# A change to a kernel

A Trainium2 kernel in raw Bass. Each change is traced through the code before it is run; then its result is given, and at the end why.

## The inputs

From the reference program:

~~~python
D_MODEL = 2048
BATCH = 1
SEQ = 512
DEPTH = 1
D_MIX = D_MODEL
WIDTH_A = D_MIX // 2
WIDTH_B = D_MIX - WIDTH_A
CHUNK = 128
HEADS_A = 8
DH_A = WIDTH_A // HEADS_A
HEADS_B = 16
DH_B = WIDTH_B // HEADS_B
Q_BLOCK = 128
EPS = 1e-6
SPLIT_SIZES = (WIDTH_A, WIDTH_A, WIDTH_A, WIDTH_B, WIDTH_B, WIDTH_B, WIDTH_B, HEADS_B)
D_IN = sum(SPLIT_SIZES)
DEPTH_2 = 2
GRID_W = 64
CTX_LEN = 256
GLA_HEADS = 4
GLA_DK = 256
GLA_DV = 256
GLA_KEY_W = GLA_HEADS * GLA_DK
GLA_VAL_W = GLA_HEADS * GLA_DV
GLA_GATE_RANK = 16
GLA_TAU = 16.0
GLA_CHUNK = 64
CONV_W = D_MODEL // 2
CONV_K = 3
POOL_W = D_MODEL
POOL_WINDOWS = (2, 4, 8, 16)
POOL_GROUP = POOL_W // len(POOL_WINDOWS)
E_SIZES = (GLA_KEY_W, GLA_VAL_W, GLA_GATE_RANK, GLA_GATE_RANK, GLA_KEY_W, GLA_VAL_W,
           CONV_W, CONV_W, CONV_W, CONV_W)
E_IN = sum(E_SIZES)
E_STATE_COLS = GLA_KEY_W + GLA_VAL_W + 2 * GLA_GATE_RANK
E_MIX = GLA_VAL_W + CONV_W
O_IN = 2 * POOL_W
LN_EPS = 1e-5
_drawn_inputs = setup_inputs
def setup_inputs(seed=0):
    out = dict(first_inputs(seed))
    for name, value in second_inputs(seed + 1).items():
        if name != "x":
            out[name + "_2"] = value
    return out
def setup_inputs(seed=0):
    import zlib
    import numpy as np
    out = dict(_drawn_inputs(seed))
    spreads = {}
    factors = {'b_ada': 4.917,
     'ln_v_b': 8.0,
     'ctx_2': 8.0,
     'c_ctx_2': 8.0,
     'b_ada_2': 6.424,
     'w_gate_f_2': 8.0,
     'b_gate_f_2': 8.0,
     'w_gate_b_2': 8.0,
     'b_gate_b_2': 8.0,
     'gla_norm_w_2': 47.913,
     'pool_scale_2': 46.305}
    for name, (base, spread) in spreads.items():
        noise = np.random.default_rng([zlib.crc32(name.encode()), seed]).standard_normal(out[name].shape)
        drawn = base * np.exp(spread * noise) if base else spread * noise
        out[name] = jnp.asarray(drawn.astype(out[name].dtype))
    for name, factor in factors.items():
        out[name] = (out[name] * factor).astype(out[name].dtype)
    return out
~~~

## The kernel

This version passes the check below. Parts that the changes do not touch are left out, as marked.

~~~python
import numpy as np
import concourse.bass as bass
from concourse import mybir
P = 128
D = 2048
S = 512
SC = 256
KT = D // P
GC = 512
NT = S // P
NTC = SC // P
EPS, LN_EPS = 1e-6, 1e-5
ALPHA = float(np.float32(4.0 ** 0.25))
TAU = 16.0
HEADS_A, HEADS_B, DH_B = 8, 16, 64
# ... lines 16 to 18 left out
RING = 4
RAW = 4
# ... lines 21 to 24 left out
    def add(name, w, col, n, mode, operand, kt=KT, tile0=0, tok=S, width=GC):
# ... lines 26 to 57 left out
    kc = 0
# ... lines 59 to 71 left out
GROUPS, FIRST, CHUNKS = plan()
DVE_EVAC = ("wo1", "wo2", "wo3", "xp", "pool")
N_START = 8
VEC = {}
# ... lines 76 to 86 left out
assert KT in [T_HEAD + sum(T_LEVEL[:n + 1]) for n in range(len(LEVELS))]
# ... lines 88 to 95 left out
def k_tile(g, t):
    return WO2_TILES[t] if g["name"] == "wo2" else g["tile0"] + t
def split_behind(n, t):
# ... lines 99 to 103 left out
    if g["name"] == "gt" and g["i"] == 3:
        return [(6, t)]
# ... lines 106 to 111 stand in the diff
    return KT * operand + (WO2_TILES.index(k) if operand == 4 else k) + 1
def early(n):
# ... lines 114 to 127 left out
AT_VA, AT_K, AT_V, AT_WST, AT_BS, AT_F, AT_FQ = 2048, 6144, 10240, 14336, 15360, 16384, 16896
AT_NEGF, AT_LOGIT, AT_PT, AT_OTOK, AT_QST, AT_KST = 2048, 3072, 4096, 5120, 14336, 15360
AT_XRES, AT_SQ, AT_RSTD, AT_SUM, AT_QSUM = 2048, 4096, 8192, 12544, 13568
AT_MR, AT_SHIFT, AT_MEAN, AT_MSQ = 6144, 6656, 7168, 7680
SHIFT_AT, SHIFTED_AT, SQUARED_AT, SCALED_AT = 3, 5, 9, 13
AT_CTOK, AT_KC, AT_VC, AT_RC, AT_WGC = 8704, 8704, 10752, 12800, 13056
AT_LAC, AT_TC, AT_STO = 0, 4096, 13056
# ... lines 135 to 141 left out
class Build:
    def __init__(self, nc, A, out):
# ... lines 144 to 147 left out
        self.op_hi = sb("op_hi", [P, KT, S], f32r)
        self.op_lo = sb("op_lo", [P, KT, S], f32r)
        self.Y = sb("Y", [P, KT, S])
        self.w_raw = sb("w_raw", [P, RAW, 2, GC])
        self.w_hi = sb("w_hi", [P, RING, GC], f32r)
        self.w_lo = sb("w_lo", [P, RING, GC], f32r)
# ... lines 154 to 163 left out
        self.ps = nc.alloc_psum_tensor("ps", [P, 8, GC], f32)
        c = self.const
        self.ident, self.ones = c[:, 0:P], c[:, P:2 * P]
# ... lines 167 to 173 left out
        self.c_sp = nc.dram_tensor("conv_spill", (P, 2 * GLA_HEADS, 4 * S), f32, kind="Internal").ap()
        self.sems = {}
        self.bank_free = [self.sem("even_banks_free"), self.sem("odd_banks_free")]
        self.w_in = [self.sem(f"weights_in_{i}") for i in range(RAW)]
# ... lines 178 to 180 left out
    def at(self, word, *shape):
        n = 1
        for k in shape:
            n *= k
        assert word + n <= ARENA, (word, shape)
        v = self.arena[:, word:word + n]
        if len(shape) == 2:
            v = v.rearrange("p (a b) -> p a b", a=shape[0])
        if len(shape) == 3:
            v = v.rearrange("p (a b c) -> p a b c", a=shape[0], b=shape[1])
        return v
    def sem(self, name):
        if name not in self.sems:
            self.sems[name] = self.nc.alloc_semaphore(name)
        return self.sems[name]
    def weight(self, g):
        name, _, part = g["w"].partition(".")
        w = self.A[name]
        w = w[0, int(part)] if part else w[0]
        return w.rearrange("(k p) n -> p k n", p=P)
# ... lines 201 to 214 left out
def sync_program(B, sp):
    A, sem, at = B.A, B.sem, B.at
# ... lines 217 to 220 left out
    for n in range(SLABS * KT):
# ... lines 222 to 226 left out
        if n == 3:
            sp.dma_start(at(AT_WS_RAW, HEADS_A, P), A["w_s"][0].rearrange("h t s -> t h s")).then_inc(sem("ws_in"), 16)
# ... lines 229 to 243 left out
    def weights(n, m, r=0):
        g = GROUPS[n]
        slot = (g["kc"] // 2 + m) % RAW
        if g["kc"] + 2 * m < 2 * RAW:
# ... lines 248 to 253 stand in the diff
                     B.weight(g)[:, tiles, g["col"]:g["col"] + g["width"]]).then_inc(B.w_in[slot], 16)
    def modulation(n, m):
        part, o = GROUPS[n]["part"], ordinal(n)
        if part is None or GROUPS[n]["name"] == "f":
# ... lines 258 to 265 left out
        sp.dma_start(B.a_raw[:, m % 2, :, :], src[:, 2 * m:2 * m + 2, c:c + GC]).then_inc(B.a_in[m % 2], 16)
    def stream(n, middle=None):
# ... lines 268 to 274 stand in the diff
            return
        for m in range(pairs):
            weights(n, m)
            if GROUPS[n]["name"] in ("ek", "xp") and n in (FIRST["ek"], FIRST["xp"] + 1) and m < 4:
                sp.wait_ge(sem("scaled"), 4 * (n != FIRST["ek"]) + m + 1)
# ... lines 280 to 285 stand in the diff
                if before:
                    modulation(n - 1, 7)
# ... lines 288 to 290 left out
    def residual(n):
        i = GROUPS[n]["i"]
        if i == 0:
            if GROUPS[n]["name"] == "wo2":
                sp.wait_ge(sem("conv_done"), 8)
            sp.wait_ge(sem("spilled"), {"wo1": 16, "wo2": 80, "wo3": 144}[GROUPS[n]["name"]])
            sp.wait_ge(B.bank_free[(n - 1) % 2], (n - 1) // 2 + 1)
        else:
            sp.wait_ge(B.bank_free[(n - 1) % 2], (n - 1) // 2 + 1)
        sp.dma_start(at(AT_XRES, 4, S), B.x_sp[:, 4 * i:4 * i + 4, :]).then_inc(sem("residual_in"), 16)
    def attention_turn(r, k):
# ... lines 302 to 307 left out
        for m in range(KT // 2):
            slot = (g["kc"] // 2 + m) % RAW
            sp.wait_ge(sem("lo_done"), r * 16 + (g["kc"] + 2 * m - 2 * RAW + 2))
# ... lines 311 to 327 left out
    def beside_store(k, i):
        sp.wait_ge(sem("beside_left"), i * 8 + (4 * k + 8))
        rows = B.c_sp[:, 2 * i + k, :] if isinstance(i, int) else \
            B.c_sp[:, bass.ds(i * 2 + k, 1), :].rearrange("p o w -> p (o w)")
        sp.dma_start(rows, B.a_raw[:, :, :, :].rearrange("p a b c -> p (a b c)")).then_inc(sem("beside_stored"), 16)
    def head_turn(i):
        g = GROUPS[FIRST["beside"]]
        for m in range(KT):
            slot = (g["kc"] // 2 + m) % RAW
            sp.wait_ge(sem("lo_done"), i * 32 + (g["kc"] + 2 * m - 2 * RAW + 2))
            col = g["col"] + m // 8 * GC
            cols = slice(col, col + GC) if isinstance(i, int) else bass.ds(i * 2 * GC + col, GC)
# ... lines 340 to 373 left out
    for n, name in enumerate(names):
# ... lines 375 to 388 left out
        stream(n, middles.get(n))
        if name == "f":
            sp.wait_ge(sem("op_tile"), KT)
# ... lines 392 to 394 left out
        if name == "q" and g["i"] == 0:
            sp.wait_ge(sem("f_summed"), 1)
            sp.dma_start(B.f_sp, B.arena[96:112, AT_F:AT_F + S]).then_inc(sem("f_spilled"), 16)
            sp.wait_ge(sem("f_spilled"), 16)
# ... lines 399 to 405 stand in the diff
        if name == "cr":
            sp.wait_ge(sem("gates_cleared"), 1)
            gate_weights(B, sp, at(AT_WGC, 2, 1024), slice(0, 1024), sem("ctx_gates_in"))
    for j in range(4):
        sp.wait_ge(sem("out_rows"), j + 1)
        cols = slice(j * GC, (j + 1) * GC)
        sp.dma_start(B.out[0].rearrange("(t p) d -> p t d", p=P)[:, :, cols], at(AT_OUT, NT, D)[:, :, cols])\
            .then_inc(sem("out_done"), 16)
    sp.wait_ge(sem("out_done"), 64)
def gate_weights(B, sp, dst, cols, signal):
    for d, (w, b) in enumerate((("w_gate_f_2", "b_gate_f_2"), ("w_gate_b_2", "b_gate_b_2"))):
        sp.dma_start(dst[16 * d:16 * d + 16, d, :], B.A[w][0][:, cols]).then_inc(signal, 16)
        sp.dma_start(dst[32:33, d, :], B.A[b][0:1, cols]).then_inc(signal, 16)
N_ROW_LOADS = 12
LAG = 3
def pool_program(B, pool):
    nc, sem, at = B.nc, B.sem, B.at
    pool.wait_ge(sem("acc_step"), 6)
    for b in range(4 * SLABS):
        g, kt = va_block(b)
        if b >= RAW:
            pool.wait_ge(sem("va_used"), b - RAW + 1)
# ... lines 428 to 433 stand in the diff
    nc.gpsimd.drain()
    nc.gpsimd.memset(B.arena[32:33, AT_RC:AT_RC + SC], 1.0)
# ... lines 436 to 443 left out
def row_loads(B, act):
    A, sem = B.A, B.sem
    rows = B.Y[:, 15, :].rearrange("p (r c) -> p r c", c=P)
    loads = 0
    def vector(name, src):
        nonlocal loads
        k, n = VEC[name], src.shape[0]
        while n:
            r, q = divmod(k, P)
            m = min(n, P - q)
            act.dma_start(rows[q:q + m, r, :], src[0:m, :]).then_inc(sem("rows_in"), 16)
# ... lines 455 to 472 left out
def scalar_program(B, act):
    nc, sem, at, ps, Y = B.nc, B.sem, B.at, B.ps, B.Y
    ACT = mybir.ActivationFunctionType
    f32 = mybir.dt.float32
    Act = nc.scalar.activation
    def high_tile(c, width):
# ... lines 479 to 481 left out
        if c >= RING:
            act.wait_ge(sem("w_used"), c - RING + 1)
        Act(B.w_hi[:, c % RING, 0:width], B.w_raw[:, raw, c % 2, 0:width], ACT.Copy).then_inc(sem("hi_done"), 1)
    def step(n, t):
        c, k, width = GROUPS[n]["kc"], GROUPS[n]["kt"], GROUPS[n]["width"]
        after = GROUPS[n + 1]["width"] if n + 1 < len(GROUPS) else 0
# ... lines 488 to 491 left out
    def ahead(n):
        c, k, width = GROUPS[n]["kc"], GROUPS[n]["kt"], GROUPS[n]["width"]
        after = GROUPS[n + 1]["width"] if n + 1 < len(GROUPS) else 0
        if k == KT and after == width and not early(n) and not split_behind(n, 0) \
                and GROUPS[n]["name"] not in ("wo1", "ck", "cv", "wo2", "wo3"):
            with act.Fori(0, 2) as r:
                for t in range(c + 4, c + 12):
                    raw = t // 2 % RAW
                    if t % 2 == 0:
                        act.wait_ge(B.w_in[raw], r * 16 + 16 * (t // (2 * RAW) + 1))
                    act.wait_ge(sem("w_used"), r * 8 + (t - RING + 1))
                    Act(B.w_hi[:, t % RING, 0:width], B.w_raw[:, raw, t % 2, 0:width],
                        ACT.Copy).then_inc(sem("hi_done"), 1)
        else:
            for t in range(early(n), k):
# ... lines 507 to 512 stand in the diff
        g = GROUPS[n]
        for operand, k in split_behind(n, t):
# ... lines 515 to 522 left out
            if g["name"] == "pool" and t == 0:
                act.wait_ge(B.bank_free[(n - 1) % 2], (n - 1) // 2 + 1)
            high_operand(k)
    def high_operand(k):
        Act(B.op_hi[:, k, :], Y[:, k, :], ACT.Copy).then_inc(sem("op_high"), 1)
# ... lines 528 to 535 left out
            high_tile(GROUPS[n]["kc"] + 4 + t, GC)
# ... lines 537 to 542 left out
    def split_hi(operand, src, tok=S, tiles=KT, ready=None):
        if operand:
            last = max(x["kc"] + x["kt"] for x in GROUPS if x["operand"] == operand - 1)
            act.wait_ge(sem("w_used"), last)
        for t in range(tiles):
            Act(B.op_hi[:, t, 0:tok], src(t), ACT.Copy).then_inc(sem("op_high"), 1)
# ... lines 549 to 552 left out
        act.wait_ge(sem("part_taken"), ordinal(last_host))
        act.wait_ge(sem("ctx_turned"), k // 2 * 2 + 2)
        if k >= 4:
            act.wait_ge(sem("op_tile"), KT * 2 + k - 3)
        act.wait_ge(sem("w_used"), GROUPS[FIRST["wo1"] + 3]["kc"] + k + 1)
        x = at(TMP, 4, S)[:, k % 4, 0:SC]
        Act(x, context_slot(ps, k), ACT.Identity, scale=B.mod[:, 160 + k:161 + k], bias=B.mod[:, 144 + k:145 + k])\
            .then_inc(sem("modulated"), 1)
        nc.scalar.drain()
        Act(B.op_hi[:, k, 0:SC], x, ACT.Copy).then_inc(sem("op_high"), 1)
    def from_mod(operand, tok=S, m=None):
# ... lines 564 to 572 left out
                act.wait_ge(sem("squares_summed"), j - 1)
# ... lines 574 to 579 left out
        Act(r, r, ACT.Exp, scale=-0.5).then_inc(sem("deviation"), 1)
# ... lines 581 to 590 left out
    def context_beside(n, t):
# ... lines 592 to 596 left out
        pair = lambda d, half: at(AT_TC + 2048 * d + 1024 * half, 2, GC)
# ... lines 598 to 614 left out
        for d, at_tile in enumerate((7, 11)):
            if place == ("ck", 1, at_tile):
# ... lines 617 to 619 left out
                Act(pair(d, 1), context_banks(ps, 1), ACT.Exp, scale=1.0 / TAU).then_inc(sem("ctx_decays"), 1)
# ... lines 621 to 632 left out
        if place == ("ek", 0, 12):
            act.wait_ge(sem("ctx_states"), 2)
            Act(states[:, 4:8, :], ps[:, 4:8, :], ACT.Copy).then_inc(sem("states_out"), 1)
    def group_squares(n, t):
        g = GROUPS[n]
        if g["name"] not in ("wo2", "wo3") or t != (SHIFTED_AT + 2 if g["i"] == 1 else SHIFTED_AT) or not g["i"]:
            return
        k, j = ("wo2", "wo3").index(g["name"]), g["i"] - 1
        act.wait_ge(sem("centred"), 7 * k + j + 1)
        if j:
# ... lines 643 to 653 stand in the diff
        Act(r, r, ACT.Ln, bias=B.eps[:, 0:1])
        nc.scalar.drain()
        Act(r, r, ACT.Exp, scale=-0.5).then_inc(sem("deviation"), 1)
# ... lines 657 to 659 left out
    def normed_operand():
        n = first_use(5)
        act.wait_ge(sem("w_used"), GROUPS[n]["kc"])
        for t in range(KT):
            act.wait_ge(sem("tile_normed"), t + 1)
            if t >= 4:
                act.wait_ge(sem("op_tile"), KT * 5 + t - 3)
# ... lines 667 to 669 left out
            Act(B.op_hi[:, t, :], x, ACT.Copy).then_inc(sem("op_high"), 1)
# ... lines 671 to 692 left out
            Act(B.op_hi[:, k, :], slab_input(B, slab)[:, t, :], ACT.Copy).then_inc(sem("op_high"), 1)
    for c in range(4):
        high_tile(c, GROUPS[FIRST["f"]]["width"])
    for n, g in enumerate(GROUPS):
# ... lines 697 to 714 left out
                act.wait_ge(sem("parked"), SLABS)
# ... lines 716 to 721 left out
        bank = 4 * (n % 2)
        free = B.bank_free[n % 2]
        if name not in DVE_EVAC:
            act.wait_ge(sem("w_used"), g["kc"] + g["kt"])
# ... lines 726 to 760 left out
        if name == "cr":
            Act(B.arena[0:32, AT_RC:AT_RC + SC], ps[0:32, bank, 0:SC], ACT.Copy).then_inc(free, 1)
        if name == "ck":
            Act(at(AT_KC, NTC, 1024)[:, :, i * GC:(i + 1) * GC], ps[:, bank:bank + 2, :], ACT.Copy).then_inc(free, 1)
        if name == "cv":
            Act(at(AT_VC, NTC, 1024)[:, :, i * GC:(i + 1) * GC], ps[:, bank:bank + 2, :], ACT.Copy).then_inc(free, 1)
            if i == 1:
                from_mod(3)
        if name == "r":
            act.wait_ge(sem("gates_cleared"), 2)
            Act(B.arena[0:32, AT_RT:AT_RT + S], ps[0:32, bank, :], ACT.Copy).then_inc(free, 1)
        if name == "ek":
# ... lines 773 to 779 left out
            Act(at(AT_GATE, KT, S)[:, 4 * i:4 * i + 4, :], banks, ACT.Silu).then_inc(free, 1)
        if name == "egb" and i == 1:
# ... lines 782 to 788 stand in the diff
        if name == "pool" and i == 3:
            act.wait_ge(free, n // 2 + 1)
# ... lines 791 to 813 left out
    nc, sem, at, ps, Y = B.nc, B.sem, B.at, B.ps, B.Y
    ACT = mybir.ActivationFunctionType
    Act = nc.scalar.activation
    logit, p_t = at(AT_LOGIT, 2, S), at(AT_PT, 2, S)
    kc = GROUPS[FIRST["ua"]]["kc"]
# ... lines 819 to 827 left out
            act.wait_ge(sem("w_used"), c - RING + 1)
# ... lines 829 to 849 left out
            act.wait_ge(sem("w_used"), kc + KT * (turn + 1))
# ... lines 851 to 861 left out
def gla_scalar(B, act):
    nc, sem, at, ps, Y = B.nc, B.sem, B.at, B.ps, B.Y
    ACT = mybir.ActivationFunctionType
    Act = nc.scalar.activation
# ... lines 866 to 869 left out
    kc = GROUPS[first]["kc"]
# ... lines 871 to 874 left out
    with act.Fori(0, GLA_HEADS) as i:
# ... lines 876 to 882 left out
                act.wait_ge(sem("w_used"), i * 32 + (c - RING + 1))
# ... lines 884 to 886 left out
            act.wait_ge(sem("w_used"), i * 32 + (kc + KT * (k + 1)))
# ... lines 888 to 900 left out
        Act(tmp, tmp, ACT.Exp, scale=-1.0)
# ... lines 902 to 932 left out
        Act(tmp[:, 0:2, :], ps[:, 4:6, :], ACT.Square).then_inc(sem("o_squared"), 1)
# ... lines 934 to 938 left out
        Act(at(AT_R, 1, S), at(AT_R, 1, S), ACT.Exp, scale=-0.5).then_inc(sem("o_deviation"), 1)
        high_to(36)
    nc.scalar.drain().then_inc(B.bank_free[(FIRST["egb"] - 1) % 2], GLA_HEADS + 1)
    nc.scalar.drain().then_inc(B.bank_free[FIRST["egb"] % 2], GLA_HEADS)
def tensor_program(B, pe):
    nc, sem, at, ps, Y = B.nc, B.sem, B.at, B.ps, B.Y
    f32 = mybir.dt.float32
    mm = nc.tensor.matmul
    def turn(out, src, rows=P):
        return nc.tensor.transpose(out, src, B.ident[0:rows, 0:rows])
    def reduce_parts(parity, out, vectors=2):
        for v in range(vectors):
            for j in range(4):
# ... lines 952 to 957 stand in the diff
        k = k_tile(g, t)
        first, last_t = t == 0, t == g["kt"] - 1
        hi, lo = B.w_hi[:, slot, :], B.w_lo[:, slot, :]
        if g["mode"] == "T":
            w, tok = g["width"], g["tok"]
            blocks = [(j, min(P, w - j * P)) for j in range((w + P - 1) // P)]
            for j, m in blocks:
                if left:
                    left(j)
                if j == 2 and t == 0 and g["name"] in ("wo2", "wo3") and g["i"] == 2:
                    pe.wait_ge(sem("shift_taken"), ("wo2", "wo3").index(g["name"]) + 1)
                if j == 3 and taken is not None:
                    pe.wait_ge(sem("part_taken"), taken)
                cols = slice(j * P, j * P + m)
                mm(ps[0:m, bank + j, 0:tok], hi[:, cols], B.op_hi[:, k, 0:tok], start=first, stop=False)
            pe.wait_ge(sem("op_tile"), operand_low)
            for j, m in blocks:
                mm(ps[0:m, bank + j, 0:tok], hi[:, j * P:j * P + m], B.op_lo[:, k, 0:tok], start=False, stop=False)
            pe.wait_ge(sem("lo_done"), low)
            for j, m in blocks:
                last = mm(ps[0:m, bank + j, 0:tok], lo[:, j * P:j * P + m], B.op_hi[:, k, 0:tok],
                          start=False, stop=last_t)
        else:
            for j in range(g["tok"] // P):
                if j == 3 and taken is not None:
                    pe.wait_ge(sem("part_taken"), taken)
                rows = slice(j * P, j * P + P)
                mm(ps[:, bank + j, :], B.op_hi[:, k, rows], hi, start=first, stop=False)
            pe.wait_ge(sem("op_tile"), operand_low)
            for j in range(g["tok"] // P):
                mm(ps[:, bank + j, :], B.op_lo[:, k, j * P:j * P + P], hi, start=False, stop=False)
            pe.wait_ge(sem("lo_done"), low)
            for j in range(g["tok"] // P):
                last = mm(ps[:, bank + j, :], B.op_hi[:, k, j * P:j * P + P], lo, start=False, stop=last_t)
        return last
    def group(n, r=None):
        g = GROUPS[n]
        c = lambda v, per: v if r is None else r * per + v
        if n == FIRST["egb"]:
            pe.wait_ge(sem("beside_left"), 4 + 8 * GLA_HEADS)
        elif n >= 2:
            pe.wait_ge(B.bank_free[n % 2], c(n // 2, 1))
        if n == FIRST["egb"] + 1:
            pe.wait_ge(sem("heads_done"), GLA_HEADS + 1)
        pending = n >= 2 and GROUPS[n - 2]["part"] is not None
        taken = c(ordinal(n - 1), 2) if pending else None
        hook = n >= 1 and GROUPS[n - 1]["part"] is not None
        if g["name"] in ("ek", "r") and n in (FIRST["ek"], FIRST["r"]):
# ... lines 1006 to 1014 stand in the diff
                    .then_inc(sem("shift_summed"), 1)
            context_beside(n, t)
            if hook and t == (11 if g["name"] == "cr" else 5):
                o = ordinal(n)
                pe.wait_ge(sem("part_tile"), c(KT * o, 2 * KT))
# ... lines 1020 to 1040 stand in the diff
            pe.wait_ge(sem("squared"), j + 1)
            for t in range(4):
                last = mm(ps[:, 7, :], B.ones, sqr[:, j % 2, t, :], start=j + t == 0, stop=j + t == 6)
            last.then_inc(sem("squares_summed"), 1)
    def context_logits(d):
        if d == 0:
            pe.wait_ge(B.bank_free[FIRST["cr"] % 2], FIRST["cr"] // 2 + 1)
            pe.wait_ge(sem("part_taken"), ordinal(FIRST["cr"]))
# ... lines 1049 to 1071 left out
    def context_states(half):
# ... lines 1073 to 1079 left out
            pe.wait_ge(sem("part_taken"), ordinal(FIRST["cv"]))
        keys, vc = at(AT_TC, 2, 2, 1024), at(AT_VC, NTC, 1024)
# ... lines 1082 to 1112 left out
            mm(ps[:, 7, :], B.ones, at(AT_SQUARES, S), start=True, stop=True).then_inc(sem("squares_summed"), 4)
# ... lines 1114 to 1125 left out
    rows = Y[:, 15, :].rearrange("p (r c) -> p r c", c=P)
# ... lines 1127 to 1130 left out
        last = turn(ps[:, 0, r * P:r * P + k], rows[0:k, r, :], k)
# ... lines 1132 to 1142 left out
        last = turn(ps[:, 5 + h // 4, h % 4 * P:(h % 4 + 1) * P], at(AT_WS_RAW, HEADS_A, P)[:, h, :])
# ... lines 1144 to 1148 left out
            pe.wait_ge(sem("parked"), slab)
# ... lines 1150 to 1190 left out
    run(F["wo1"] + 2, 1)
# ... lines 1192 to 1194 left out
    group(F["ek"])
# ... lines 1196 to 1200 left out
    pe.wait_ge(sem("part_taken"), o - 1)
    pe.wait_ge(sem("part_tile"), KT * o)
    reduce_parts((o - 1) % 2, ps[:, 7, :], 1).then_inc(sem("part_summed"), 1)
    gla_tensor(B, pe, tile_products)
# ... lines 1205 to 1211 stand in the diff
    run(F["gt"] + 2, 1)
# ... lines 1213 to 1219 stand in the diff
            k = 4 * j + t
            if k >= 4:
# ... lines 1222 to 1225 left out
def mixer_tensor(B, pe, reduce_parts):
    nc, sem, at, ps, Y = B.nc, B.sem, B.at, B.ps, B.Y
    mm = nc.tensor.matmul
    for n in (FIRST["v"], FIRST["v"] + 1):
        pe.wait_ge(B.bank_free[n % 2], n // 2 + 1)
    o = ordinal(FIRST["v"] + 2)
    pe.wait_ge(sem("part_taken"), o - 1)
# ... lines 1233 to 1235 left out
    for h in range(HEADS_A):
        if h == HEADS_A - 1:
            pe.wait_ge(sem("part_taken"), o)
# ... lines 1239 to 1242 left out
    pe.wait_ge(sem("mixed"), HEADS_A)
    pe.sem_inc(sem("scores"), 1)
# ... lines 1245 to 1247 left out
def attention_tensor(B, pe, tile_products):
    nc, sem, at, ps, Y = B.nc, B.sem, B.at, B.ps, B.Y
    mm = nc.tensor.matmul
    keys, v = at(AT_K, 8, S), at(AT_V, NT, 1024)
    logit, p_t, o_tok = at(AT_LOGIT, 2, S), at(AT_PT, 2, S), at(AT_OTOK, 2, NT, P)
    kc = GROUPS[FIRST["ua"]]["kc"]
    def tile(s):
        turn, t = divmod(s, KT)
        pe.wait_ge(sem("hi_done"), kc + s + 1)
        def left(bank):
            pe.wait_ge(sem("gate_left"), 4 * turn + bank + 1)
        tile_products(GROUPS[FIRST["ua"] + turn], 0, (kc + s) % RING, t, kc + s + 1, left=left if t == 0 else None)\
            .then_inc(sem("w_used"), 1)
# ... lines 1261 to 1264 left out
        last.then_inc(sem("o_turned"), 1)
    for s in range(UNITS + 2):
# ... lines 1267 to 1276 stand in the diff
            pe.wait_ge(sem("o_scaled"), u + 2)
            head = u // 4
            for c in range(u % 4 + 1):
                last = mm(ps[:, 7, DH_B * (u % 2):DH_B * (u % 2 + 1)], p_t[:, u % 2, c * P:(c + 1) * P],
                          v[:, c, DH_B * head:DH_B * (head + 1)], start=c == 0, stop=c == u % 4)
            last.then_inc(sem("pv"), 1)
        if outputs is not None:
# ... lines 1284 to 1298 left out
    pe.wait_ge(sem("o_taken"), HEADS_B // 2)
def gla_tensor(B, pe, tile_products):
    nc, sem, at, ps = B.nc, B.sem, B.at, B.ps
    mm = nc.tensor.matmul
# ... lines 1303 to 1308 left out
    kc = GROUPS[FIRST["beside"]]["kc"]
    with pe.Fori(0, GLA_HEADS) as i:
# ... lines 1311 to 1320 left out
                    .then_inc(sem("w_used"), 1)
# ... lines 1322 to 1325 left out
        pe.wait_ge(sem("part_taken"), ordinal(FIRST["beside"]))
# ... lines 1327 to 1339 left out
        for n in range(len(LEVELS)):
# ... lines 1341 to 1343 left out
            keys, queries = (level_buffer(B, n)[:, w, :, :] for w in range(2))
            for b in range(NT):
                block = slice(b * P, (b + 1) * P)
# ... lines 1347 to 1373 left out
        for a in range(2):
            cols = slice(a * P, (a + 1) * P)
# ... lines 1376 to 1387 left out
def vector_program(B, dve):
    nc, sem, at, ps, Y = B.nc, B.sem, B.at, B.ps, B.Y
    ALU, AX = mybir.AluOpType, mybir.AxisListType
    f32 = mybir.dt.float32
    V = nc.vector
# ... lines 1393 to 1395 left out
            dve.wait_ge(sem("w_used"), c - RING + 1)
        V.tensor_tensor(B.w_lo[:, c % RING, 0:width], B.w_raw[:, c // 2 % RAW, c % 2, 0:width],
                        B.w_hi[:, c % RING, 0:width].bitcast(f32), ALU.subtract).then_inc(sem("lo_done"), 1)
    def part_tile(n, t):
# ... lines 1400 to 1410 left out
        for v, first in enumerate(vectors):
            col = B.vec[:, first + t:first + t + 1]
# ... lines 1413 to 1420 left out
        after = GROUPS[n + 1]["width"] if n + 1 < len(GROUPS) else 0
# ... lines 1422 to 1425 left out
            low_tile(g["kc"] + 4 + t, g["width"])
        elif after:
            low_tile(g["kc"] + 4 + t, after)
# ... lines 1429 to 1439 left out
        after = GROUPS[n + 1]["width"] if n + 1 < len(GROUPS) else 0
        before = GROUPS[n - 1]["part"] if n else None
# ... lines 1442 to 1447 left out
                    dve.wait_ge(sem("w_used"), r * 8 + (x - RING + 1))
                    V.tensor_tensor(B.w_lo[:, x % RING, 0:width], B.w_raw[:, x // 2 % RAW, x % 2, 0:width],
                                    B.w_hi[:, x % RING, 0:width].bitcast(f32), ALU.subtract).then_inc(sem("lo_done"), 1)
# ... lines 1451 to 1470 left out
        V.scalar_tensor_tensor(out=v[:, :, 1:], in0=u[:, :, :-1], scalar=tap[0], in1=v[:, :, 1:],
                               op0=ALU.mult, op1=ALU.add)
        V.drain()
        V.scalar_tensor_tensor(out=v[:, :, :-1], in0=u[:, :, 1:], scalar=tap[2], in1=v[:, :, :-1],
                               op0=ALU.mult, op1=ALU.add)
# ... lines 1476 to 1482 left out
        V.drain().then_inc(sem("part_taken"), 1)
# ... lines 1484 to 1491 left out
            .then_inc(sem("op_tile"), 1)
    def last_use(operand):
        return max(x["kc"] + x["kt"] for x in GROUPS if x["operand"] == operand)
    def modulate(operand, shift, scale, src, tok=S, ready=None):
        if operand:
            dve.wait_ge(sem("w_used"), last_use(operand - 1))
# ... lines 1498 to 1504 left out
                    dve.wait_ge(sem("op_tile"), KT * operand + t - 3)
# ... lines 1506 to 1511 left out
                dve.wait_ge(sem("op_high"), KT * operand + u + 1)
# ... lines 1513 to 1517 left out
        dve.wait_ge(sem("op_high"), split_count(operand, k))
        split_lo(k, Y[:, k, :])
    def split_beside(n, t):
        for operand, k in split_behind(n, t):
# ... lines 1522 to 1549 left out
    def statistics_beside(n, t):
# ... lines 1551 to 1554 left out
        if i == 1 and t == SHIFTED_AT:
# ... lines 1556 to 1560 left out
            V.drain().then_inc(sem("centred"), 1)
            add_tiles(AT_SUM, y, True)
        if i and t == SQUARED_AT:
            dve.wait_ge(sem("tile_squared"), 7 * k + i)
            add_tiles(AT_QSUM, at(AT_SQ, 4, S), i == 1)
            if i == 3:
                add_pair(AT_SUM)
                add_pair(AT_QSUM)
            V.drain().then_inc(sem("squares_added"), 1)
            if i == 3 and not k:
                b, gain = (B.vec[:, VEC[v]:VEC[v] + 16] for v in ("ln_b", "ln_g"))
                shift, scale = B.mod[:, 96:112], B.mod[:, 112:128]
                V.tensor_tensor(B.small[:, 72:88], b, scale, ALU.mult)
                V.drain()
# ... lines 1575 to 1582 stand in the diff
        mean, msq, r = (at(w, S) for w in (AT_MEAN, AT_MSQ, AT_RSTD))
        dve.wait_ge(sem("summed"), k + 1)
        V.tensor_scalar(mean, ps[:, bank, :], 1.0 / D, None, ALU.mult)
# ... lines 1586 to 1588 left out
        dve.wait_ge(sem("squares_summed"), 8 + k + 1)
        V.scalar_tensor_tensor(out=r, in0=ps[:, bank + 1, :], scalar=1.0 / D, in1=msq,
# ... lines 1591 to 1600 left out
    def normed_operand():
# ... lines 1602 to 1604 left out
        for p in range(KT // 2):
            for t in (2 * p, 2 * p + 1):
                dve.wait_ge(sem("op_high"), KT * 5 + t + 1)
# ... lines 1608 to 1613 left out
    def stream_statistics(n, t):
        g = GROUPS[n]
        if not (g["name"] == "wo1" and g["i"] and t == SQUARED_AT or g["name"] == "ck" and not g["i"] and t == 0):
            return
        j = n - FIRST["wo1"] - (g["name"] == "ck")
        dve.wait_ge(sem("stream_squared"), j)
        add_tiles(AT_SQUARES, at(AT_SQ, 4, S), j == 1)
# ... lines 1621 to 1634 stand in the diff
                                          op0=ALU.mult, op1=ALU.add)
            if k and i == 3:
                last.then_inc(sem("centred"), 1)
        return last
    def context_low(k):
        dve.wait_ge(sem("op_high"), KT * 2 + k + 1)
        split_lo(k, at(TMP, 4, S)[:, k % 4, 0:SC], SC)
    def context_beside(n, t):
        place = (GROUPS[n]["name"], GROUPS[n]["i"], t)
        if place[:2] == ("wo1", 3) and t >= 2:
            context_low(t - 2)
        if place == ("cr", 0, 6):
            m = n - 1
            dve.wait_ge(sem("w_used"), GROUPS[m]["kc"] + KT)
            V.drain()
            stream_added(m).then_inc(B.bank_free[m % 2], 1)
        pair = lambda base, d, half: at(base + 2048 * d + 1024 * half, 2, GC)
        if place == ("ck", 0, 3):
            dve.wait_ge(sem("squares_summed"), 8)
# ... lines 1654 to 1678 left out
    def accumulate(n):
        slab, kt = divmod(n, KT)
        sums = B.acc[:, slab % 2, :, :].rearrange("p v c -> p (v c)")
        col = B.vec[:, VEC["c"] + kt:VEC["c"] + kt + 1]
# ... lines 1683 to 1697 left out
        V.scalar_tensor_tensor(out=B.mod[:, 16 + k:16 + k + SLAB], in0=B.mod[:, 16 + k:16 + k + SLAB], scalar=1.0,
                               in1=B.vec[:, VEC["norm_g"] + k:VEC["norm_g"] + k + SLAB], op0=ALU.add, op1=ALU.mult)
# ... lines 1700 to 1773 left out
    for n, g in enumerate(GROUPS):
# ... lines 1775 to 1788 left out
        bank = 4 * (n % 2)
# ... lines 1790 to 1835 left out
        if name == "v" and i == 1:
            take_part(g["part"], ps[:, 7, :], ordinal(n + 1))
            dve.wait_ge(sem("bs_in"), 16)
            for h in range(HEADS_A):
                dve.wait_ge(sem("mixing"), h + 1)
                V.tensor_tensor(Y[:, h, :].rearrange("p (b t) -> p b t", t=P),
                                ps[:, h, :].rearrange("p (b t) -> p b t", t=P),
                                at(AT_BS, HEADS_A, P)[:, h:h + 1, :].to_broadcast([P, NT, P]), ALU.add)\
                    .then_inc(sem("mixed"), 1)
            V.drain().then_inc(sem("logits"), 8)
            V.drain().then_inc(sem("tmp_free"), 1)
        if name in TMP_USERS:
            dve.wait_ge(sem("tmp_full"), tmp_uses(n) + 1)
            if name == "gb" and i == 0:
                dve.wait_ge(sem("o_taken"), HEADS_B // 2)
# ... lines 1851 to 1856 left out
        if name in ("wo1", "wo2", "wo3"):
            k = ("wo1", "wo2", "wo3").index(name)
            if name == "wo1" and i == 3:
# ... lines 1860 to 1866 stand in the diff
                last.then_inc(free, 1)
            if k and i == 0:
                V.drain()
                s = at(AT_SUM, 2, S)
                V.tensor_tensor(s, Y[:, 0:2, :], Y[:, 2:4, :], ALU.add)
                V.drain()
                add_pair(AT_SUM)
                V.drain().then_inc(sem("shift_added"), 1)
            if k and i in (1, 2):
                V.drain().then_inc(sem("centred"), 1)
                add_tiles(AT_SUM, Y[:, 4 * i:4 * i + 4, :])
            if k and i == 3:
                statistics(k - 1)
            if name == "wo2" and i == 3:
# ... lines 1881 to 1965 left out
def gla_vector(B, dve):
# ... lines 1967 to 1978 left out
    with dve.Fori(0, GLA_HEADS) as i:
# ... lines 1980 to 2016 left out
        def distance(n):
# ... lines 2018 to 2023 left out
            keys, queries = (seg(level_buffer(B, n)[:, w, :, :]) for w in range(2))
# ... lines 2025 to 2148 left out
def constants():
    i = np.arange(P)
    row, col = i[:, None], i[None, :]
# ... lines 2152 to 2157 left out
    for h in LEVELS:
        pair = (row // (2 * h) == col // (2 * h)) & (row // h != col // h)
# ... lines 2160 to 2178 left out
~~~

## The check

Each version is built for the chip and then run in the instruction-level simulator with its race detector on. The run must end, and the outputs must be finite and agree with the reference within bounds. A version can fail by a data race, a semaphore race, a deadlock, NaN or inf, wrong values, a read of memory that it has not written, or a refusal by the build. The simulator fills memory that was never written with NaN and refuses most reads of bytes that still belong to an earlier tile. The race detector takes semaphore waits and drains, with what follows from them, as order. Queue order serves between TensorE's matmuls and transposes, except in the row-tile case below; on another engine it does not order a compute instruction's write after an earlier compute instruction's read, whatever the distance. It also counts as data races, when nothing orders them, two engines on one PSUM bank and 32-partition quadrant, reads included; two matmuls from different row tiles of one tiling mode into one bank and quadrant; and two Pool instructions in which different Q7 cores both read or both write the same 16 partitions, the cores being counted from each operand's start partition. A wait on an engine's compute instruction covers its earlier compute instructions. Most reads of SBUF or PSUM bytes last written under another tensor's name are refused, padding included.

## Change 1, to the kernel above

~~~diff
--- before.py
+++ after.py
@@ -106,6 +106,8 @@
     if g["name"] == "pool" and g["i"]:
         return [(7, 4 * (g["i"] - 1) + t)]
     return []
+def by_blocks(g):
+    return g["name"] in ("wo2", "wo3") and g["i"] == 3
 LAST_TILES = {1: (12, 13, 14, 15), 4: (4, 5, 6, 7), 7: (12, 13, 14, 15)}
 LAST_STEPS = 5
 def split_count(operand, k):
@@ -248,6 +250,12 @@
             sp.wait_ge(sem("va_used"), 4 * (SLABS - 1) + value_order(SLABS - 1).index(m) + 1)
         if g["kc"] + 2 * m >= 2 * RAW:
             sp.wait_ge(sem("lo_done"), r * 8 + (g["kc"] + 2 * m - 2 * RAW + 2))
+        if by_blocks(g):
+            block, half = divmod(m, 2)
+            sp.dma_start(B.w_raw[:, slot, :, :].rearrange("p a (k c) -> p (a k) c", c=P),
+                         B.weight(g)[:, 8 * half:8 * half + 8, g["col"] + block * P:g["col"] + (block + 1) * P])\
+                .then_inc(B.w_in[slot], 16)
+            return
         first = k_tile(g, 2 * m) - g["tile0"]
         tiles = slice(first, first + 2) if isinstance(r, int) else bass.ds(r * 8 + 2 * m, 2)
         sp.dma_start(B.w_raw[:, slot, :, 0:g["width"]],
@@ -268,7 +276,7 @@
         pairs = GROUPS[n]["kt"] // 2
         before = n and GROUPS[n - 1]["part"] is not None
         if GROUPS[n]["part"] is None and not before and not middle and pairs == 8 and GROUPS[n]["name"] != "egb" \
-                and n != FIRST["ek"]:
+                and n != FIRST["ek"] and not by_blocks(GROUPS[n]):
             with sp.Fori(0, 2) as r:
                 for m in range(4):
                     weights(n, m, r)
@@ -280,6 +288,8 @@
                 sp.dma_start(B.x_sp[:, 4 * m:4 * m + 4, :], B.Y[:, 4 * m:4 * m + 4, :]).then_inc(sem("spilled"), 16)
             if GROUPS[n]["name"] == "egb":
                 conv_loads(GROUPS[n]["i"], m)
+            if by_blocks(GROUPS[n]) and m == 5:
+                residual(n)
             if m < LAG and before and not (middle and m == 2):
                 modulation(n - 1, 8 - LAG + m)
             if middle and m == 1:
@@ -399,7 +409,7 @@
             for b in range(NT):
                 sp.dma_start(at(AT_FQ, NT, HEADS_B)[:, b, :],
                              B.f_sp[:, b * P:(b + 1) * P].rearrange("h p -> p h")).then_inc(sem("f_cols_in"), 16)
-        if name in ("wo1", "wo2", "wo3"):
+        if name in ("wo1", "wo2", "wo3") and not by_blocks(g):
             residual(n)
         if name == "wo1" and g["i"] == 2:
             sp.dma_start(at(AT_CTOK, NTC, D), A["ctx_2"][0].rearrange("(n p) d -> p n d", p=P)).then_inc(sem("ctx_in"), 16)
@@ -428,6 +438,16 @@
         pool.dma_start(B.w_raw[:, b % RAW, :, :],
                        B.weight(GROUPS[g])[:, kt:kt + 2, GROUPS[g]["col"]:GROUPS[g]["col"] + GC])\
             .then_inc(B.va_in[b % RAW], 16)
+    queries = at(AT_QST, 2, S)
+    pool.wait_ge(sem("mixed"), HEADS_A)
+    nc.gpsimd.memset(queries[DH_B:P, 0, :], 0.0)
+    nc.gpsimd.memset(queries[0:DH_B, 1, :], 0.0)
+    for h in range(HEADS_B):
+        rows = slice(DH_B * (h % 2), DH_B * (h % 2 + 1))
+        if h >= 2:
+            pool.wait_ge(sem("scores"), 4 * (h - 1) + 1)
+        nc.gpsimd.tensor_copy(queries[rows, h % 2, :], B.Y[rows, 8 + h // 2, :])
+        nc.gpsimd.drain().then_inc(sem("queries_in"), 1)
     n = FIRST["wo1"]
     pool.wait_ge(B.bank_free[n % 2], n // 2 + 1)
     nc.gpsimd.memset(at(AT_WGC, 1, 2048)[0:33, 0, :], 0.0)
@@ -507,6 +527,8 @@
                 step(n, t)
                 split_beside(n, t)
                 group_squares(n, t)
+                if by_blocks(GROUPS[n]) and t in (10, 11, 13):
+                    last_square(GROUPS[n]["name"] == "wo3", (10, 11, 13).index(t))
                 stream_squares(n, t)
                 context_beside(n, t)
     def split_beside(n, t):
@@ -643,11 +665,10 @@
             act.wait_ge(sem("squares_added"), 3 * k + j)
         Act(at(AT_SQ, 2048), Y[:, 4 * j:4 * j + 4, :].rearrange("p a b -> p (a b)"),
             ACT.Square).then_inc(sem("tile_squared"), 1)
-    def last_squares(k):
+    def last_square(k, b):
         act.wait_ge(sem("squares_added"), 3 * k + 3)
-        for t in range(4):
-            act.wait_ge(sem("centred"), 7 * k + 4 + t)
-            Act(at(AT_SQ, 4, S)[:, t, :], Y[:, 12 + t, :], ACT.Square).then_inc(sem("tile_squared"), 1)
+        act.wait_ge(sem("centred"), 7 * k + 4 + b)
+        Act(at(AT_SQ, 4, S)[:, b, :], Y[:, 12 + b, :], ACT.Square).then_inc(sem("tile_squared"), 1)
     def deviation(k):
         act.wait_ge(sem("variance"), k + 3)
         r = at(AT_RSTD, S)
@@ -782,7 +803,7 @@
             act.wait_ge(sem("mixer_out"), 2)
             last_tiles(4)
         if name in ("wo2", "wo3") and i == 3:
-            last_squares(name == "wo3")
+            last_square(name == "wo3", 3)
             deviation(name == "wo3")
         if name == "wo2" and i == 3:
             normed_operand()
@@ -952,6 +973,20 @@
                 last = mm(out[:, 4 * v + j:4 * v + j + 1], B.acc[:, parity, v, j * P:(j + 1) * P], B.ones[:, 0:1],
                           start=True, stop=True)
         return last
+    def block_products(g, n, slot, t, low, taken=None):
+        block, quarter = divmod(t, 4)
+        if taken is not None:
+            pe.wait_ge(sem("part_taken"), taken)
+        dst = ps[:, 4 * (n % 2) + block, :]
+        pieces = [(4 * quarter + k, slice(k * P, (k + 1) * P)) for k in range(4)]
+        for k, cols in pieces:
+            mm(dst, B.w_hi[:, slot, cols], B.op_hi[:, k, :], start=k == 0, stop=False)
+        for k, cols in pieces:
+            mm(dst, B.w_hi[:, slot, cols], B.op_lo[:, k, :], start=False, stop=False)
+        pe.wait_ge(sem("lo_done"), low)
+        for k, cols in pieces:
+            last = mm(dst, B.w_lo[:, slot, cols], B.op_hi[:, k, :], start=False, stop=k == KT - 1)
+        return last
     def tile_products(g, n, slot, t, low, taken=None, left=None):
         operand_low = KT * g["operand"] + g["tile0"] + t + 1
         bank = 4 * (n % 2)
@@ -1006,9 +1041,15 @@
             pe.wait_ge(sem("states_out"), 1 + (n == FIRST["r"]))
         for t in range(g["kt"]):
             pe.wait_ge(sem("hi_done"), c(g["kc"] + t + 1, 32))
-            pe.wait_ge(sem("op_high"), KT * g["operand"] + g["tile0"] + t + 1)
-            tile_products(g, n, (g["kc"] + t) % RING, t, c(g["kc"] + t + 1, 32),
-                          taken if t == 0 else None).then_inc(sem("w_used"), 1)
+            if by_blocks(g):
+                pe.wait_ge(sem("op_tile"), KT * (g["operand"] + 1))
+                block_products(g, n, (g["kc"] + t) % RING, t, g["kc"] + t + 1, taken if t == 12 else None)\
+                    .then_inc(sem("w_used"), 1)
+                last_sums(g["name"] == "wo3", t)
+            else:
+                pe.wait_ge(sem("op_high"), KT * g["operand"] + g["tile0"] + t + 1)
+                tile_products(g, n, (g["kc"] + t) % RING, t, c(g["kc"] + t + 1, 32), taken if t == 0 else None)\
+                    .then_inc(sem("w_used"), 1)
             if g["name"] in ("wo2", "wo3") and g["i"] == 1 and t == SHIFT_AT:
                 pe.wait_ge(sem("shift_added"), ("wo2", "wo3").index(g["name"]) + 1)
                 mm(ps[:, 4 * ((n + 1) % 2) + 2, :], B.ones, at(AT_SUM, S), start=True, stop=True)\
@@ -1020,21 +1061,23 @@
                 pe.wait_ge(B.bank_free[(n - 1) % 2], c((n - 1) // 2 + 1, 1))
                 reduce_parts((o - 1) % 2, ps[:, 4 * ((n + 1) % 2) + 3, :],
                              2 if ctx_part(GROUPS[n - 1]["part"]) else 1).then_inc(sem("part_summed"), 1)
-    def last_sums(k):
+    def last_sums(k, t):
         n = FIRST[("wo2", "wo3")[k]] + 3
         bank = 4 * ((n + 1) % 2)
-        pe.wait_ge(B.bank_free[(n - 1) % 2], (n - 1) // 2 + 1)
-        pe.wait_ge(sem("squares_added"), 3 * k + 3)
-        mm(ps[:, bank, :], B.ones, at(AT_SUM, S), start=True, stop=False)
-        mm(ps[:, bank + 1, :], B.ones, at(AT_QSUM, S), start=True, stop=False)
-        for t in range(4):
-            pe.wait_ge(sem("centred"), 7 * k + 4 + t)
-            last = mm(ps[:, bank, :], B.ones, Y[:, 12 + t, :], start=False, stop=t == 3)
-            if t == 3:
+        if t == 11:
+            pe.wait_ge(B.bank_free[(n - 1) % 2], (n - 1) // 2 + 1)
+            pe.wait_ge(sem("squares_added"), 3 * k + 3)
+            mm(ps[:, bank, :], B.ones, at(AT_SUM, S), start=True, stop=False)
+            mm(ps[:, bank + 1, :], B.ones, at(AT_QSUM, S), start=True, stop=False)
+        for b in {12: (0,), 13: (1,), 14: (2,), 15: (3,)}.get(t, ()):
+            pe.wait_ge(sem("centred"), 7 * k + 4 + b)
+            last = mm(ps[:, bank, :], B.ones, Y[:, 12 + b, :], start=False, stop=b == 3)
+            if b == 3:
                 last.then_inc(sem("summed"), 1)
-            pe.wait_ge(sem("tile_squared"), 7 * k + 4 + t)
-            last = mm(ps[:, bank + 1, :], B.ones, at(AT_SQ, 4, S)[:, t, :], start=False, stop=t == 3)
-        last.then_inc(sem("squares_summed"), 1)
+            pe.wait_ge(sem("tile_squared"), 7 * k + 4 + b)
+            last = mm(ps[:, bank + 1, :], B.ones, at(AT_SQ, 4, S)[:, b, :], start=False, stop=b == 3)
+            if b == 3:
+                last.then_inc(sem("squares_summed"), 1)
     def norm_squares():
         sqr = at(AT_SQ, 2, 4, S)
         for j in range(4):
@@ -1205,7 +1248,6 @@
     run(F["egb"], 1)
     run(F["wo2"], 1)
     run(F["wo2"] + 2, 1)
-    last_sums(0)
     run(F["xp"], 1)
     run(F["xp"] + 2, 1)
     run(F["gt"], 1)
@@ -1213,7 +1255,6 @@
     for i in range(4):
         group(F["pool"] + i)
     run(F["wo3"], 2)
-    last_sums(1)
     for j in range(4):
         pe.wait_ge(sem("scaled"), 4 * 2 + j + 1)
         for t in range(NT):
@@ -1267,10 +1308,10 @@
         outputs = (s - 11) // 8 if s >= 11 and s % 8 == 3 else None
         if s < UNITS:
             pair, half, b = s // 8, s // 4 % 2, s % 4
-            rows = slice(DH_B * half, DH_B * (half + 1))
             pe.wait_ge(sem("score_slots"), s + 1)
-            mm(ps[:, 4 + s % 2, 0:P * (b + 1)], Y[rows, 8 + pair, b * P:(b + 1) * P],
-               keys[rows, pair, 0:P * (b + 1)], start=True, stop=True).then_inc(sem("scores"), 1)
+            pe.wait_ge(sem("queries_in"), s // 4 + 1)
+            mm(ps[:, 4 + s % 2, 0:P * (b + 1)], at(AT_QST, 2, S)[:, half, b * P:(b + 1) * P],
+               keys[:, pair, 0:P * (b + 1)], start=True, stop=True).then_inc(sem("scores"), 1)
         if s >= 2:
             u = s - 2
             pe.wait_ge(sem("p_taken"), u + 2)
@@ -1575,8 +1616,13 @@
                 V.tensor_tensor(shift, shift, B.small[:, 72:88], ALU.add)
                 V.tensor_tensor(scale, scale, gain, ALU.mult)
                 V.drain()
-        if t == SCALED_AT:
+        if t == (5 if by_blocks(g) else SCALED_AT):
             residual_scaled(k + 1, i)
+        if by_blocks(g) and t in (6, 8, 12):
+            block = (6, 8, 12).index(t)
+            dve.wait_ge(sem("w_used"), g["kc"] + 4 * block + 4)
+            V.drain()
+            stream_added(n, block)
     def statistics(k):
         n = FIRST[("wo2", "wo3")[k]] + 3
         bank = 4 * ((n + 1) % 2)
@@ -1621,14 +1667,14 @@
         if j == 4:
             add_pair(AT_SQUARES)
         V.drain().then_inc(sem("stream_squares_added"), 1)
-    def stream_added(n):
+    def stream_added(n, only=None):
         name, i = GROUPS[n]["name"], GROUPS[n]["i"]
         k = ("wo1", "wo2", "wo3").index(name)
         gate = 48 * k + 32
         x = at(AT_XRES, 4, S)
         if not k:
             dve.wait_ge(sem("residual_in"), 16 * (i + 1))
-        for t in range(4):
+        for t in range(4) if only is None else (only,):
             f = 4 * i + t
             last = V.scalar_tensor_tensor(out=Y[:, f, :], in0=ps[:, 4 * (n % 2) + t, :],
                                           scalar=B.mod[:, gate + f:gate + f + 1], in1=x[:, t, :],
@@ -1860,7 +1906,7 @@
                 context_low(KT - 2)
                 context_low(KT - 1)
                 continue
-            last = stream_added(n)
+            last = stream_added(n, 3 if by_blocks(g) else None)
             if k and i == 3:
                 V.drain().then_inc(free, 1)
             else:
~~~

### Trace

1. Hunks, in order.
- `by_blocks(g)`: true for group i=3 of wo2 and wo3.
- `weights`: for those groups a w_raw slot gets 8 k-tiles by 128 columns; semaphore w_in.
- `stream`: no Fori for them, and `residual(n)` moves to m == 5 (AT_XRES, residual_in).
- `pool_program`: two memsets and 16 copies into `at(AT_QST, 2, S)`; waits mixed and scores, raises new queries_in.
- ACT: `last_square` at t = 10, 11, 13 and at the end (AT_SQ, tile_squared).
- PE: `block_products`; `group` waits op_tile, then calls `last_sums(k, t)`; the old calls go.
- Attention scores read AT_QST over 128 rows.
- DVE: `residual_scaled` at t = 5, `stream_added(n, block)` at t = 6, 8, 12, and block 3 at the end.

2. Weight layout. `block, half = divmod(m, 2)`; the destination "p a (k c) -> p (a k) c" merges, since the a step of 512 equals 4·128. Tile t = 2m + a holds k-tiles 8·half + 4a to +3. On PE `block, quarter = divmod(t, 4)`: t = 0 takes k 0..3 of block 0; t = 6 (m = 3, a = 0) takes block 1, half 1, k 8..11, and quarter = 2 gives 4·2 = 8; t = 15 takes block 3, k 12..15. Does the WO2_TILES order matter? Both the DMA and `B.op_hi[:, k, :]` use the natural index, and the source is not routed through `k_tile`. The match holds.

3. Does `start=k == 0` restart the bank every quarter? In the loop k comes from `pieces`, so it is 4·quarter + k; it is 0 only at t = 0, 4, 8, 12, and 15 only at each block's last tile, in the w_lo pass. Each block has one start, which clears its own bank. Interleaved `last_sums` matmuls go to the other parity's banks.

4. Operands. All of op_hi and op_lo are read from t = 0. `pe.wait_ge(sem("op_tile"), KT * (g["operand"] + 1))` is 80 for operand 4 and 128 for operand 7. It equals the old `operand_low` at t = 15 and was reached in group i=0. The low split follows op_high on DVE, so op_hi is covered. The weight slot is still guarded by hi_done and `lo_done` at kc + t + 1.

5. SP order. `weights(n, 5)` waits lo_done at kc + 10 - 8 + 2 = kc + 4, which DVE reaches while ending group n-1, because `low_tile(g["kc"] + 4 + t, ...)` runs four ahead. `residual(n)` then waits for `bank_free[(n - 1) % 2]`, raised by the last read of AT_XRES in group n-1, so the overwrite is ordered. That DVE work needs nothing of m = 6 or 7. DVE at t = 5 needs weights to tile 9 (m = 4) and the residual, both issued by then. No cycle.

6. DVE blocks. At t = 6 the wait is w_used ≥ kc+4 (tiles 0..3, block 0 complete); at t = 8, kc+8; at t = 12, kc+12. The low tile of step t already needed kc+t+1 (for wo3 at t = 12, which makes none, that of step 11 needed kc+12), so none can hang. PE by then writes a later bank, so no bank is shared. `residual_scaled` at t = 5 writes what t = 6 reads, and `V.drain()` stands between. Block 3 comes through `stream_added(n, 3 ...)`, then `V.drain().then_inc(free, 1)`.

7. Is Y[:, 12..14] overwritten too early, with tiles of the same operand still being split from Y? w_used ≥ kc+4 implies that PE passed the full op_tile count. ACT's reads precede op_high, which DVE waited for; DVE's own reads lie before the drain. `residual` at i=0 also waited for the spills (80 and 144). That closes the write.

8. Statistics counts, k = 0. centred is 3 before group 3 (i=1 shift, i=1 end, i=2 end); the blocks give 4, 5, 6, 7, against waits 7k+4+b. tile_squared is 2 before, 3 from ACT at t = 5, then 4..7. DVE at t = 9 waits tile_squared 3 and raises squares_added to 3. ACT at t = 10 waits for 3 before overwriting AT_SQ, which DVE has read. ACT t = 11 needs centred 5 (DVE t = 8); t = 13 needs 6 (DVE t = 12). k = 1 adds 7 and 3.

9. PE waits. After tile 11: squares_added 3 comes from DVE t = 9, which needs tile 9. Tile 12: b = 0 needs ACT t = 10. Tile 13: b = 1, ACT t = 11. Tile 14: b = 2, ACT t = 13, needing w_used kc+14, already given. Tile 15: b = 3 needs the final block and `last_square(..., 3)`, whose w_used kc+16 is raised before `last_sums`. No cycle. The first sum waits for `bank_free` of group n-1, so its banks are empty. Group xp cannot overwrite the sums early: its operand 5 comes from the norm that reads them.

10. Does `run(F["wo3"], 2)` unroll? `run` is left out. The printed `g["i"] == 1` and `g["i"] == 2` branches in `group` and `tile_products` are already Python tests on i; a register loop over pairs would omit the i=2 shift_taken wait and repeat the i=1 sum in a live bank. The passing kernel therefore calls each wo2 and wo3 group by its own index. Closed by that.

11. AT_QST covers words 14336..15359, the same as AT_WST (8·128). PE reads AT_WST in mixing; DVE waits `mixing` h+1 and raises mixed; Pool waits mixed ≥ 8. The reads are ordered before the memsets. AT_V ends at 14336 and AT_BS starts at 15360. Other hidden users of this range during attention cannot be seen and are not guessed at.

12. Queries source. Y[:, 8 + h//2, :] was evacuated before mixing, since `mixer_tensor` waits `bank_free` of both parities through v+1. Any later overwrite by attention outputs follows o_turned, which follows that pair's scores, which followed queries_in. The read is ordered before it.

13. Slot reuse. Scores start at 1 (`pe.sem_inc(sem("scores"), 1)`), so unit s leaves s+2. Head h-2 ends at unit 4h-5, value 4h-3 = 4(h-1)+1, exactly the Pool wait: h = 2 → 5, h = 15 → 57. PE at s = 8 waits queries_in 3, given after scores 5, reached at s = 3. At s = 60 it waits 16. No cycle.

14. Pool cores. Operands start at partition 0 or 64 with 64 rows; the map for rows 64..127 is the same for memset and copies, and likewise for rows 0..63. Memset and copy bytes are disjoint, and a drain ends each head before queries_in. The Trainium skill says GpSimd cannot touch PSUM; all operands here are SBUF fp32.

15. Score values. Slot 0 has rows 64..127 zero, slot 1 rows 0..63 zero; the other head's keys are multiplied by zero and are written and finite. The contraction of 128 gives the same 64-row product. Both memsets precede the first drain, so no NaN is read.

16. Weighing: every count closes and no fault was found. The riskiest access is the Pool write into AT_QST over AT_WST, closed by `pool.wait_ge(sem("mixed"), HEADS_A)` and the scores wait; next is the early write of Y[:, 12], closed by the full op_tile wait and `V.drain()`. What remains is an unseen user of that arena range. The forecast is a pass.

Verdict before the run: it passes the check (chance of passing: 84 in 100).

### Result

The version passed the check.

## Why change 1 passed

A near version deadlocked:

~~~text
DeadlockException: Deadlock detected!
simulate(): machine quiescent with 16 timeline(s) still parked — deadlock:
  Core 0: DVE waits for SP, SP waits for DVE.
  The program has branches, so an instruction said to be still to come may never run.
  Core 0: DVE is stuck at I-10524 (TensorScalarPtr, kernel.py:1574): residual_in (Sem139) is 112 and must be >= 128. SP I-1480 (DMACopy, kernel.py:308) would add 16, but comes 1 instruction after I-1478, where SP is stuck; 4 more instructions would add to it.
  Core 0: SP is stuck at I-1478 (DMACopy, kernel.py:274): part_tile (Sem123) is 388 and must be >= 390. DVE I-10531 (TensorScalarPtr, kernel.py:1456) would add 1, but comes 5 instr
~~~

From that version to this one:

~~~diff
--- before.py
+++ after.py
@@ -289,4 +289,6 @@
             if GROUPS[n]["name"] == "egb":
                 conv_loads(GROUPS[n]["i"], m)
+            if by_blocks(GROUPS[n]) and m == 5:
+                residual(n)
             if m < LAG and before and not (middle and m == 2):
                 modulation(n - 1, 8 - LAG + m)
@@ -408,5 +410,5 @@
                 sp.dma_start(at(AT_FQ, NT, HEADS_B)[:, b, :],
                              B.f_sp[:, b * P:(b + 1) * P].rearrange("h p -> p h")).then_inc(sem("f_cols_in"), 16)
-        if name in ("wo1", "wo2", "wo3"):
+        if name in ("wo1", "wo2", "wo3") and not by_blocks(g):
             residual(n)
         if name == "wo1" and g["i"] == 2:
@@ -1615,10 +1617,11 @@
                 V.tensor_tensor(scale, scale, gain, ALU.mult)
                 V.drain()
-        if t == (3 if by_blocks(g) else SCALED_AT):
+        if t == (5 if by_blocks(g) else SCALED_AT):
             residual_scaled(k + 1, i)
-        if by_blocks(g) and t in (4, 8, 12):
-            dve.wait_ge(sem("w_used"), g["kc"] + t)
+        if by_blocks(g) and t in (6, 8, 12):
+            block = (6, 8, 12).index(t)
+            dve.wait_ge(sem("w_used"), g["kc"] + 4 * block + 4)
             V.drain()
-            stream_added(n, t // 4 - 1)
+            stream_added(n, block)
     def statistics(k):
         n = FIRST[("wo2", "wo3")[k]] + 3
~~~

The weakest place is the order on SP between the residual load and the modulation loads. DVE needs the residual inside group i=3, no longer only late in it. A line that keeps this right is `if by_blocks(GROUPS[n]) and m == 5:` with `residual(n)`, placed before that trip's modulation loads.

The near version called `residual(n)` only after `stream(n, ...)` and read it at t = 3. Its message fits that. `residual_in` is 112, seven loads, and DVE needs the eighth, 128, which is group wo2 i=3. SP stands at a DMA waiting for `part_tile` 390 and has 388, that is 384 + 4. The missing tiles come from DVE behind its residual wait. SP's next `residual_in` increment lies behind its own wait. That SP was near the end of the stream, at modulation pair 4 of this group, is likely; the modulation waits are not printed.

Now SP issues the load after `weights(n, 5)`, whose wait is `lo_done` kc + 4, and after `bank_free` of group n-1. Neither needs DVE to pass its new read at t = 5. The rule comes from the code and the message: on one in-order queue, a load must not stand behind a wait whose producer needs that load. The two versions differ both in where the load is issued and in when DVE reads it, and neither edit is run alone: not t = 3 with the m == 5 load, and not t = 5 with the load after the stream.

On a chip. No chip run of this version is shown, and a pass in the simulator leaves that open.

The trace in hindsight. Step 5 decided it: it recounted `lo_done` kc + 4 and found the load needs nothing of m = 6 or 7. Step 5 left one risk unexamined, though: it never weighed the `part_tile` waits of the modulation loads on the same SP queue, which is the cycle the near version met. Step 16 ranked the AT_QST writes as riskiest; the near run points to the residual load. Step 10 rests on the left-out `run`, inferred from `g["i"]` tests. Step 11 left open hidden users of AT_QST; the pass settles that for the simulator only.

To carry over. When a change makes an engine consume a load earlier in a loop, list every wait that stands before that load on its issuing queue, auxiliary streams included, and check that none needs the consumer to pass its new wait.
